# A change to a kernel

A Trainium2 kernel in raw Bass. Each change is traced through the code before it is run; then its result is given, and at the end why.

## The inputs

From the reference program:

~~~python
D_MODEL = 1024
BATCH = 1
SEQ = 512
DEPTH = 2
DEC_BATCH = 8
DEC_SEQ = 8
PAST_LEN = 256
PAGE_SIZE = 128
HEAD_DIM = 64
CONV_K = 4
RMS_EPS = 1e-6
MLP_HIDDEN = 4 * D_MODEL
QUERY_BLOCK = 128
N_AB = (DEPTH + 1) // 2
N_CD = DEPTH // 2
SSM_HEADS = D_MODEL // 64
SSM_HEAD_DIM = 64
SSM_INNER = SSM_HEADS * SSM_HEAD_DIM
SSM_GROUPS = 2
SSM_STATE = 128
SSM_CONV_DIM = SSM_INNER + 2 * SSM_GROUPS * SSM_STATE
SSM_CHUNK = 128
NSA_HEADS = D_MODEL // 64
NSA_KV_HEADS = 2
NSA_REP = NSA_HEADS // NSA_KV_HEADS
NSA_BLOCK = 64
NSA_TOPK = 16
NSA_WINDOW = 512
NSA_CMP_HIDDEN = 256
GDN_HEADS = D_MODEL // 128
GDN_HEAD_DIM = 128
GDN_WIDTH = GDN_HEADS * GDN_HEAD_DIM
GDN_CHUNK = 64
DIL_PATTERNS = ((128, 1), (512, 4), (2048, 16))
DIL_GROUPS = len(DIL_PATTERNS)
DIL_HEADS_PER_GROUP = 8
AB_IN = SSM_INNER + SSM_CONV_DIM + SSM_HEADS + NSA_HEADS * HEAD_DIM + 6 * NSA_KV_HEADS * HEAD_DIM + 3 * NSA_HEADS
AB_MIX = SSM_INNER + NSA_HEADS * HEAD_DIM
NEG = -1e30
~~~

The reference program's inputs, by name, type and shape:

~~~text
x_prompt: float32 [1, 512, 1024]
x_sample: float32 [8, 8, 1024]
cache_ssm_conv: float32 [1, 8, 3, 1536]
state_ssm: float32 [1, 8, 16, 64, 128]
cache_nsa_kv: float32 [1, 20, 128, 4, 2, 64]
cache_nsa_win_kv: float32 [1, 8, 256, 2, 2, 64]
cache_gdn_conv: float32 [1, 8, 3, 3072]
state_gdn: float32 [1, 8, 8, 128, 128]
cache_dil0_kv: float32 [1, 8, 128, 2, 8, 64]
cache_dil1_kv: float32 [1, 8, 256, 2, 8, 64]
cache_dil2_kv: float32 [1, 8, 256, 2, 8, 64]
page_table: int32 [8, 2]
norm_mix_pre: float32 [2, 1024]
norm_mix_post: float32 [2, 1024]
norm_mlp_pre: float32 [2, 1024]
norm_mlp_post: float32 [2, 1024]
mlp_w1: float32 [2, 1024, 4096]
mlp_w2: float32 [2, 4096, 1024]
ab_w_in: float32 [1, 1024, 4416]
ab_w_out: float32 [1, 2048, 1024]
ssm_conv_w: float32 [1, 4, 1536]
ssm_conv_b: float32 [1, 1536]
ssm_dt_bias: float32 [1, 16]
ssm_a_log: float32 [1, 16]
ssm_d: float32 [1, 16]
ssm_norm_w: float32 [1, 1024]
nsa_pe_k: float32 [1, 64, 64]
nsa_pe_v: float32 [1, 64, 64]
nsa_ck_w1: float32 [1, 4096, 256]
nsa_ck_w2: float32 [1, 256, 64]
nsa_cv_w1: float32 [1, 4096, 256]
nsa_cv_w2: float32 [1, 256, 64]
cd_w_in: float32 [1, 1024, 8720]
cd_w_out: float32 [1, 1536, 1024]
gdn_conv_w: float32 [1, 4, 3072]
gdn_dt_bias: float32 [1, 8]
gdn_a_log: float32 [1, 8]
gdn_norm_w: float32 [1, 128]
~~~

## The kernel

This version passes the check below. Parts that the changes do not touch are left out, as marked.

~~~python
from contextlib import ExitStack, contextmanager
import numpy as np
import concourse.bass as bass
from concourse import mybir
F32 = mybir.dt.float32
F32R = mybir.dt.float32r
I32 = mybir.dt.int32
ALU = mybir.AluOpType
ACT = mybir.ActivationFunctionType
AX = mybir.AxisListType
P = 128
D = 1024
KT = D // P
SEQ = 512
NB, NS = 8, 8
TS = NB * NS
NT = SEQ // P
# ... lines 18 to 21 left out
PAST = 256
PAGE = 128
PAGES = 2
HD = 64
EPS = 1e-6
HID = 4 * D
NEG = -1e30
CONVK = 4
SH = 16
SCONV = 1536
NH = 16
REP = 8
# ... lines 34 to 37 left out
DW = DH * HD
# ... lines 39 to 97 left out
    K.at, K.fast = {}, []
# ... lines 99 to 168 left out
    K.chunks = plan
    K.end, K.split_at, K.split_parts = [], [], []
# ... lines 171 to 177 left out
    K.hi_sent = K.lo_sent = 0
# ... lines 179 to 188 left out
    K.short = [K.at["mlp", layer] + n for layer in range(2) for n in range(2, 4 * MLP_ROUNDS)]
    K.high_slot, K.high_free, held = {}, {}, {}
# ... lines 191 to 239 left out
def split_high(K, act, last, part=PRODUCTS):
# ... lines 241 to 285 left out
    act.activation(ss, ss, ACT.Ln, scale=1.0 / n, bias=K.eps[0:ss.shape[0], :]).then_inc(link, 1)
    act.wait_ge(link, 1)
    return act.activation(ss, ss, ACT.Exp, scale=-0.5)
def half_of(b):
    return slice(b * HALF, (b + 1) * HALF)
def first_norm(nc, K, HW, rowp):
# ... lines 292 to 296 left out
    with ExitStack() as ctx:
        def tmp(name, shape, dt=I32):
            return ctx.enter_context(nc.sbuf_tensor(name, shape, dt))
# ... lines 300 to 486 left out
        last = split_products(pe, K.PS[:, 2 * pair + b, 0:HALF],
                              [((wh[:, k, c], wl[:, k, c]), (K.HH[:, k, x], K.HTr[:, k, x])) for k in range(KT)])
    return last
def wide_matmuls(K, pe, W, t, bank, half, ks=range(KT // 2)):
# ... lines 491 to 510 left out
def project(nc, K, name, units, masks=None, sync=None, early=(), ahead=0, wide_ahead=0):
# ... lines 512 to 523 left out
    with stage(nc, f"{name}_act", f"{name}_dve") as (block, act_done, dve_done):
# ... lines 525 to 561 left out
        def evacuate(eng, name_):
            for i, (chunk, mode, at, e, evac) in enumerate(units):
                if name_ == "act" and (i == 0 or units[i - 1][0] != chunk):
                    split_high(K, eng, chunk + 1)
                if e == name_:
                    eng.wait_ge(K.mm, first + i + 1)
                    evac(eng, place[i], at).then_inc(sem[e], 1)
# ... lines 569 to 618 left out
class LevelMasks:
    def __init__(self, nc, ctx):
        self.diff, self.xr, self.fi, self.pi, self.t1, self.t2, self.lo = (
            ctx.enter_context(nc.sbuf_tensor(f"l_{n}", [P, P], I32)) for n in ("diff", "xr", "fi", "pi", "t1", "t2", "lo"))
# ... lines 623 to 643 left out
class DilatedMasks:
    def __init__(self, nc, ctx):
        def tmp(name, shape):
            return ctx.enter_context(nc.sbuf_tensor(f"j_{name}", shape, I32))
# ... lines 648 to 696 left out
    for to, at, n in cols:
# ... lines 698 to 703 left out
        last = pe.transpose(K.PS[:, bank, c * n:(c + 1) * n], rows[0:n, c * P:(c + 1) * P], K.ident[0:n, 0:n])
# ... lines 705 to 710 left out
def project_conv(nc, K, name, first, n_ch, HW, bias, SX, keep, work, state, qk=None, decays=None, ahead=0, levels=None):
# ... lines 712 to 717 left out
    before = K.end[first - 1] if first else 0
# ... lines 719 to 723 left out
    if c:
        U = TT * SH
        dtf, laf, lf, af, ef = (x[:].rearrange("p t h -> p (t h)") for x in (c.dt, c.la, c.dlast, c.acs, c.eacs))
    with stage(nc, f"{name}_raw", f"{name}_kept", f"{name}_tap", f"{name}_conv",
# ... lines 728 to 801 left out
        def _(act):
            if c:
                act.copy(in_halves(c.DTT[:, 0:TOK]), K.PS[0:SH, 6:8, 0:HALF]).then_inc(dt_out, 1)
            for u in range(n_ch):
# ... lines 806 to 829 left out
                if c and u == 1:
                    act.wait_ge(exp_in, 1)
                    act.activation(c.sm[0][:], c.sm[0][:], ACT.Exp, scale=-1.0).then_inc(exp_out, 1)
# ... lines 833 to 850 left out
        def _(dve):
# ... lines 852 to 856 left out
            for u in range(n_ch):
# ... lines 858 to 861 left out
                if c and u == 1:
# ... lines 863 to 865 left out
                    dve.scalar_tensor_tensor(c.sm[0][:], dtf, -1.0, dtf, ALU.mult, ALU.max).then_inc(exp_in, 1)
# ... lines 867 to 909 left out
        last = pe.transpose(K.PS[0:27, 5 + c // 4, (c % 4) * P:(c % 4 + 1) * P], keep[:, c, :], K.ident[:])
    return last
def store_conv_state(K, sp, rows, out_p, out_s, cols):
    for to, at, n in cols:
# ... lines 914 to 916 left out
def units_ahead(K, pe, W, halves, pair=None):
    for at, b in halves:
        last = half_projection(K, pe, W, at, at if pair is None else pair, b)
# ... lines 920 to 924 left out
        last = split_products(pe, K.PS[0:n, bank + b, 0:HALF],
                              [((wh[:, k, :], wl[:, k, :]), (K.HH[:, k, half_of(b)], K.HTr[:, k, half_of(b)])) for k in range(KT)])
# ... lines 927 to 938 left out
def ssm(nc, K, HW, rowp):
    NCH = SCONV // P
    with ExitStack() as ctx:
        def sb(name, shape):
            return ctx.enter_context(nc.sbuf_tensor(name, shape, F32))
# ... lines 944 to 951 left out
        sm = [sb(f"s_sm{i}", [P, TT * SH]) for i in range(3)]
# ... lines 953 to 964 left out
def ssd_tiles(nc, K, SX, Y, dt, la, dlast, acs, eacs, rowp, h0a):
    with ExitStack() as ctx:
        def sb(name, shape):
            return ctx.enter_context(nc.sbuf_tensor(name, shape, F32))
# ... lines 969 to 982 left out
        with ExitStack() as c2:
# ... lines 984 to 987 left out
            with stage(nc, "tr_done", "x_copied", "ul_ready", "yd_ready", "tok_ready", "cb_done", "cb_masked", "r_done", "r_read",
# ... lines 989 to 1100 left out
                def _(act):
# ... lines 1102 to 1107 left out
                    def exps(t, hq):
                        n = 4 * t + hq
                        act.wait_ge(r_read, n + 1)
                        m = M[:, t % 2, 4 * hq:4 * hq + 4, :]
                        act.activation(m, m, ACT.Exp, scale=-1.0).then_inc(m_exp, 1)
                    def decay_masks(t):
                        for hq in range(4):
# ... lines 1115 to 1122 left out
                            act.activation(ehl[:, t % 2, 4 * hq:4 * hq + 4], R[:, :, P - 1], ACT.Exp).then_inc(r_read, 1)
# ... lines 1124 to 1196 left out
def ssd_sample(nc, K, Y, la, eacs, xdw, Btok, H, tmp, h0T, CTm, low, h0, request_state, chunk):
    HP = SH // 2
    GROUPS = 4
    with ExitStack() as ctx:
# ... lines 1201 to 1205 left out
        with stage(nc, "lax_ready", "bm_ready", "turned", "t_copied", "yoff_done", "cd_mm", "cd_ready", "s_mm", "s_read",
# ... lines 1207 to 1212 left out
            def _(act):
                for b in range(NB):
# ... lines 1215 to 1218 left out
                    if b == 0:
                        act.wait_ge(cd_mm, 1)
                        act.activation(cdv[:].rearrange("p q b -> p (q b)"), K.PS[:, 6, 0:HP * NB],
                                       ACT.Exp).then_inc(cd_ready, 1)
            @block.tensor
            def _(pe):
                def turn(b):
                    if b == 0:
                        pe.wait_ge(K.h0_in[0], 32)
                    if b == 1:
                        pe.wait_ge(h_new, 1)
                    if b == 2:
                        pe.wait_ge(K.h0_in[1], 16 * (NB - 2))
                    if b >= 2:
                        pe.wait_ge(t_copied, b - 1)
                    for q in range(HP):
                        last = pe.transpose(turned_at(b)[:, q * P:(q + 1) * P], h0[b][:, q, :], K.ident[:])
                    last.then_inc(turned, 1)
# ... lines 1237 to 1315 left out
def ssm_gate(nc, K, Y, chunk):
    with ExitStack() as ctx:
        SZ = ctx.enter_context(nc.sbuf_tensor("g_SZ", [P, 2, WIDE], F32))
        masks = SampleMasks(nc, ctx, 3, ((0, 1),))
        turn = (NT, *range(NT))
# ... lines 1321 to 1374 left out
def ssm_norm(nc, K, Y, chunk):
    with ExitStack() as ctx:
# ... lines 1377 to 1379 left out
        with stage(nc, "sq_done", "rs_link", "rs_done", "h_ready", "t_done", "yt_copied", "nw_in") as (
# ... lines 1381 to 1388 left out
            def _(act):
# ... lines 1390 to 1392 left out
                for t in range(TT):
                    if t:
                        act.wait_ge(sq_done, t)
                    act.activation(SQ[:], Y[:, t, :], ACT.Square, accum_out=ss[:, t:t + 1]).then_inc(sq_done, 1)
# ... lines 1397 to 1428 left out
SCALE = HD ** -0.5
def nsa(nc, K):
    with ExitStack() as ctx:
        def sb(name, shape):
            return ctx.enter_context(nc.sbuf_tensor(name, shape, F32))
        QT = sb("a_QT", [P, REP, TOK])
        KV = sb("a_KV", [P, TT, 768])
# ... lines 1436 to 1468 left out
        def sync(sp, act_done, dve_done, done_by):
# ... lines 1470 to 1480 left out
            sp.dma_start(K.o_nsa_kv_p[0, 0].rearrange("(t p) k g d -> p t (k g d)", p=P), KV[:, 0:NT, 0:512]).then_inc(K.state_out, 16)
            sp.dma_start(K.o_nsa_kv_s[0].rearrange("b s k g d -> (b s) (k g d)"), KV[0:TS, NT, 0:512]).then_inc(K.state_out, 16)
            sp.dma_start(K.o_nsa_win_p[0, 0].rearrange("(t p) k g d -> p t (k g d)", p=P), KV[:, 0:NT, 512:768]).then_inc(K.state_out, 16)
            for b in range(NB):
                sp.dma_start(K.o_nsa_win_s[0, b, PAST - NS:].rearrange("s k g d -> s (k g d)"),
                             KV[b * NS:(b + 1) * NS, NT, 512:768]).then_inc(K.state_out, 16)
# ... lines 1487 to 1502 left out
def nsa_compress(nc, K, chunk, rows, pe_rows, w2, QT, KV, KTT, KCT, VC, VCZ, PCT, GT):
    R = 2 * RG
    PER = 6
# ... lines 1506 to 1513 left out
    S = work[:, 1024:1536].rearrange("p (t h n) -> p t h n", t=NT, h=NH)
    mx, sm = (work[:, 1536 + 64 * i:1600 + 64 * i].rearrange("p (t h) -> p t h", t=NT) for i in range(2))
    flat = S.rearrange("p t h n -> p (t h) n")
    m2, s2 = mx.rearrange("p t h -> p (t h)"), sm.rearrange("p t h -> p (t h)")
    with stage(nc, "pe_turned", "k_turned", "k_copied", "turned", "t_copied", "hid_silu", "hid_turned", "hid_copied", "out_mm",
# ... lines 1519 to 1525 left out
        def _(act):
# ... lines 1527 to 1533 left out
            act.activation(flat, flat, ACT.Exp, scale=SCALE).then_inc(exp_done, 1)
# ... lines 1535 to 1538 left out
        def _(pe):
# ... lines 1540 to 1548 left out
            def products(kv, c):
                W = chunk_wait(K, pe, chunk + 4 * kv + c)
                for k in range(8 * c, 8 * c + 8):
                    if k % PER == 0 or k == 8 * c:
                        pe.wait_ge(t_copied, kv * NG + k // PER + 1)
# ... lines 1554 to 1606 left out
        def _(dve):
# ... lines 1608 to 1638 left out
            dve.wait_ge(exp_done, 1)
            do(dve.tensor_reduce(s2, flat, AX.X, ALU.add))
            do(dve.reciprocal(s2, s2))
            do(dve.tensor_tensor(sm, sm, GT[:, 0:NT, 0:NH], ALU.mult))
# ... lines 1643 to 1653 left out
                dve.tensor_tensor(VCZ[:, REP * g:REP * (g + 1), :], bc(K.PS[:, 0, g * HD:(g + 1) * HD], 1, REP),
                                  bc(K.SELH[:, REP * g:REP * (g + 1)], 2, HD), ALU.mult)
def request_rows(K, b):
    rows = K.HF[:].rearrange("p k n -> p (k n)")[:, 1024 * b:1024 * (b + 1)] if b < 5 else \
        K.HT[:].rearrange("p k n -> p (k n)")[:, 1024 * (b - 3):1024 * (b - 2)]
    return rows.rearrange("p (j n c) -> p j n c", j=2, n=PAGES)
def request_queries(KV, b):
    return KV[:, b // 2, (b % 2) * P:(b % 2 + 1) * P]
def request_values(KV, b):
    c = (256, 512)[b // 4]
    return KV[0:2 * NS + SBLK, b % 4, c:c + P]
def nsa_prompt(nc, K, QT, KV, KTT, VCZ, PCT, GT, VC, GS):
    units = [(m, i, js) for m in range(REP) for i in range(NT) for js in (((0, 1),) if i < NT // 2 else ((0,), (1,)))]
    N = len(units)
    PER = N // REP
    fronts = [0]
    for _, _, js in units:
        fronts.append(fronts[-1] + 2 * len(js))
# ... lines 1672 to 1682 stand in the diff
            def gate(u, j, g):
                m, i, _ = units[u]
                at = (j + 1) * NH + g * REP + m
                return GT[:, i, at:at + 1]
            def tiles(u):
                return len(units[u][2]) * (units[u][1] + 1)
            def part(u, a):
                L = (units[u][1] + 1) * P
                return slice(a * L, (a + 1) * L)
            @block.sync
            def _(sp):
                for b in range(NB):
                    sp.dma_start(request_rows(K, b)[:, 0], K.past[b, :, 256:512].rearrange("(n p) c -> p n c", p=P))\
                      .then_inc(K.request_in, 16)
                    sp.dma_start(request_rows(K, b)[:, 1], K.nsa_win[0, b].rearrange("(n p) k g d -> p n (k g d)", p=P))\
                      .then_inc(K.request_in, 16)
                for h in range(2):
                    b0, c = 4 * h, (256, 512)[h]
                    sp.dma_start(KV[0:NS, 0:4, c:c + P], K.o_nsa_win_s[0, b0:b0 + 4, PAST - NS:, 1].rearrange("b s g d -> s b (g d)"))                      .then_inc(K.request_in, 16)
                    for b in range(b0, b0 + 4):
                        sp.dma_start(request_values(KV, b)[NS:NS + SBLK], VC[NBLK + SBLK * b:NBLK + SBLK * (b + 1), :])\
                          .then_inc(K.request_in, 16)
                    sp.dma_start(KV[NS + SBLK:2 * NS + SBLK, 0:4, c:c + P],
# ... lines 1706 to 1720 left out
            @block.tensor
            def _(pe):
                def scores(u):
                    m, i, js = units[u]
                    if u >= 2:
                        pe.wait_ge(nm_ready, fronts[u - 1])
                    for a, j in enumerate(js):
                        for g in range(2):
                            r = slice(g * HD, (g + 1) * HD)
                            last = pe.matmul(K.PS[:, 2 * (u % 2) + g, part(u, a)], QT[r, m, i * P:(i + 1) * P],
                                             KTT[r, j, 0:(i + 1) * P], start=True, stop=True, skip_group_check=True)
                    last.then_inc(s_mm, 1)
                def turn(u):
                    pe.wait_ge(p_even, u + 1)
                    pe.wait_ge(p_odd, u + 1)
                    if u:
                        pe.wait_ge(t_act, u)
# ... lines 1738 to 1744 stand in the diff
                    out = [K.PS[g * HD:(g + 1) * HD, 6 + m % 2, :] for g in range(2)]
                    if i == 0:
                        if m >= 2:
                            pe.wait_ge(y_out, m - 1)
                        for g in range(2):
                            pe.matmul(out[g], VCZ[:, g * REP + m, :], PCT[:].rearrange("p t n -> p (t n)"), start=True,
                                      stop=False, skip_group_check=True)
                    pe.wait_ge(t_act, u + 1)
                    pe.wait_ge(t_dve, u + 1)
                    for n in range(tiles(u)):
# ... lines 1755 to 1799 stand in the diff
                for g in range(2):
                    r = slice(g * HD, (g + 1) * HD)
                    for b in range(NB):
                        t0 = SEQ + b * NS
                        pool.tensor_copy(request_queries(KV, b)[r, g * HD:(g + 1) * HD].rearrange("p (i m) -> p i m", i=NS),
                                         QT[r, :, t0:t0 + NS].rearrange("p m i -> p i m"))
            @block.vector
            def _(dve):
                do = Chain(dve, dve_link)
                def front(u):
# ... lines 1810 to 1851 stand in the diff
    SMALL = 2 * NS + SBLK
    FULL = 2 * PAST + SMALL
    cols = (slice(NK + SBLK, FULL), slice(0, NK))
    with ExitStack() as ctx:
        def sb(name, shape):
            return ctx.enter_context(nc.sbuf_tensor(name, shape, F32))
        spare = K.HT[:].rearrange("p k n -> p (k n)")
        KTb = spare[:, 0:8 * P].rearrange("p (s c) -> p s c", s=2)
        PT = spare[:, 8 * P:12 * P].rearrange("p (n c) -> p n c", n=4)
        E = sb("q_E", [P, 4, FULL])
        MK = sb("q_MK", [P, 2 * PAST + NS])
        PTs = sb("q_PTs", [SMALL, P])
        Pc = sb("q_Pc", [P, NB, SBLK])
        mc = sb("q_mc", [P, NB])
        mx = sb("q_mx", [P, NB, 2])
        sm = sb("q_sm", [P, NB, 2])
        with stage(nc, "k_turned", "k_copied", "c_mm", "c_ready", "c_exp", "s_mm", "nm_ready", "exp_done", "p_ready",
                   "turned", "t_copied", "pv_done", "y_out", "dve_link") as (
                block, k_turned, k_copied, c_mm, c_ready, c_exp, s_mm, nm_ready, exp_done, p_ready,
                turned, t_copied, pv_done, y_out, dve_link):
# ... lines 1872 to 1875 left out
            def _(pe):
                def turn_keys(b):
                    if b:
                        pe.wait_ge(k_copied, b)
                    for j in range(2):
                        for n in range(PAGES):
                            c = (2 * j + n) * P
                            last = pe.transpose(K.PS[:, 0, c:c + P], request_rows(K, b)[:, j, n, 0:P], K.ident[:])
                    last.then_inc(k_turned, 1)
                def compressed():
                    for b in range(NB):
                        last = pe.matmul(K.PS[:, 6, 256 + SBLK * b:256 + SBLK * (b + 1)], request_queries(KV, b),
                                         KCT[:, NBLK + SBLK * b:NBLK + SBLK * (b + 1)], start=True, stop=True)
                    last.then_inc(c_mm, 1)
                def scores(b):
                    pe.wait_ge(k_copied, b + 1)
                    if b >= 2:
                        pe.wait_ge(nm_ready, 2 * (b - 1))
                    t0 = SEQ + b * NS
                    for j, (new, old) in enumerate(((0, NS), (PAST, 0))):
                        bank = 2 + 2 * (b % 2) + j
                        pe.matmul(K.PS[:, bank, new:new + NS], request_queries(KV, b), KTT[:, j, t0:t0 + NS], start=True, stop=True)
                        pe.matmul(K.PS[:, bank, old:old + PAST], request_queries(KV, b), KTb[:, b % 2, j * PAST:(j + 1) * PAST],
                                  start=True, stop=True).then_inc(s_mm, 1)
                def values(b):
                    pe.wait_ge(t_copied, 2 * (b + 1))
                    if b:
                        pe.wait_ge(y_out, b)
                    for j in range(2):
                        for n in range(PAGES):
                            for g in range(2):
                                r = slice(g * HD, (g + 1) * HD)
                                pe.matmul(K.PS[r, 7, 0:HD], request_rows(K, b)[:, j, n, P + g * HD:P + (g + 1) * HD],
                                          PT[:, 2 * (1 - j) + n, r], start=(j == 0 and n == 0), stop=False, skip_group_check=True)
                    for g in range(2):
                        r = slice(g * HD, (g + 1) * HD)
                        last = pe.matmul(K.PS[r, 7, 0:HD], request_values(KV, b)[:, r], PTs[:, r], start=False, stop=True, skip_group_check=True)
                    last.then_inc(pv_done, 1)
                def turn(b):
                    pe.wait_ge(p_ready, b + 1)
                    if b:
                        pe.wait_ge(t_copied, 2 * b)
                    for n, o in enumerate((0, P, PAST + SMALL, PAST + SMALL + P)):
                        pe.transpose(K.PS[:, 1, n * P:(n + 1) * P], E[:, b % 4, o:o + P], K.ident[:])
                    pe.transpose(K.PS[0:SMALL, 6, 0:P], E[:, b % 4, PAST:PAST + SMALL], K.ident[:]).then_inc(turned, 1)
# ... lines 1921 to 1933 left out
            def _(act):
# ... lines 1935 to 1940 left out
                for b in range(NB):
# ... lines 1942 to 1945 left out
                    for j in range(2):
                        act.wait_ge(nm_ready, 2 * b + j + 1)
                        act.activation(E[:, b % 4, cols[j]], E[:, b % 4, cols[j]], ACT.Exp, scale=-1.0, bias=mx[:, b, j:j + 1],
                                       accum_out=sm[:, b, j:j + 1]).then_inc(exp_done, 1)
                    if b == 0:
                        act.wait_ge(c_ready, 1)
                        act.activation(Pc[:], Pc[:], ACT.Exp, scale=SCALE).then_inc(c_exp, 1)
            @block.vector
            def _(dve):
                do = Chain(dve, dve_link)
                def front(b):
                    if b >= 4:
                        dve.wait_ge(turned, b - 3)
                    for j in range(2):
                        dve.wait_ge(s_mm, 2 * b + j + 1)
                        dve.tensor_tensor_reduce(E[:, b % 4, cols[j]], K.PS[:, 2 + 2 * (b % 2) + j, 0:NK],
                                                 MK[:, (1 - j) * PAST:(1 - j) * PAST + NK], -SCALE, -NEG, ALU.add, ALU.min,
                                                 mx[:, b, j:j + 1]).then_inc(nm_ready, 1)
# ... lines 1964 to 1975 left out
                def back(b):
                    dve.wait_ge(exp_done, 2 * (b + 1))
                    do(dve.reciprocal(sm[:, b, :], sm[:, b, :]))
                    dve.tensor_copy(E[:, b % 4, NK:NK + SBLK], Pc[:, b, :])
                    for j in range(2):
                        last = dve.tensor_scalar(E[:, b % 4, cols[j]], E[:, b % 4, cols[j]], sm[:, b, j:j + 1], GS[:, b, 1 + j:2 + j],
                                                 ALU.mult, ALU.mult)
                    last.then_inc(p_ready, 1)
                def weights(b):
                    dve.wait_ge(turned, b + 1)
                    if b:
                        dve.wait_ge(pv_done, b)
                    dve.tensor_copy(PT.rearrange("p n c -> p (n c)"), K.PS[:, 1, :]).then_inc(t_copied, 1)
                    dve.tensor_copy(PTs[:], K.PS[0:SMALL, 6, 0:P]).then_inc(t_copied, 1)
                def y(b):
                    t0 = SEQ + b * NS
                    dve.wait_ge(pv_done, b + 1)
                    dve.tensor_copy(K.YT[:, 8:16, t0:t0 + NS], K.PS[:, 7, 0:HD].rearrange("p (i m) -> p m i", i=NS)).then_inc(y_out, 1)
# ... lines 1994 to 2021 left out
def chain_rms(K, act, C, b, n):
    rs = K.PS[:, C.bank + b, 0:HALF]
    act.wait_ge(C.ones, n)
    act.activation(rs, rs, ACT.Ln, scale=1.0 / D, bias=K.eps[:]).then_inc(C.link, 1)
    act.wait_ge(C.link, n)
    act.activation(rs, rs, ACT.Exp, scale=-0.5).then_inc(C.rs, 1)
# ... lines 2028 to 2030 left out
def chain_x(K, dve, C, b, ks, n=None):
# ... lines 2032 to 2051 left out
def chain_add(K, pool, C, b, ks=range(1, KT)):
# ... lines 2053 to 2067 left out
def chain_high(K, act, C, b):
    x = half_of(b)
    for k in range(KT):
        act.wait_ge(C.h, KT * b + k + 1)
        act.copy(K.HH[:, k, x], K.HT[:, k, x]).then_inc(C.hh, 1)
def chain_low(K, pool, C, b):
    x = half_of(b)
    for k in range(KT):
        pool.wait_ge(C.hh, KT * b + k + 1)
        pool.tensor_tensor(K.HTr[:, k, x], K.HT[:, k, x], K.HH[:, k, x].bitcast(F32), ALU.subtract).then_inc(C.hl, 1)
def half_product(K, pe, out, wh, wl, c, b, C=None):
# ... lines 2079 to 2101 left out
def layer_tail(nc, K, layer, parts):
# ... lines 2103 to 2106 left out
    before = K.end[mix - 1]
# ... lines 2108 to 2120 left out
    with ExitStack() as ctx:
        def sb(name, shape, dt=F32):
            return ctx.enter_context(nc.sbuf_tensor(f"lt{layer}_{name}", shape, dt))
# ... lines 2124 to 2126 left out
        K.WX = sb("WX", [P, PRODUCTS * QP], F32R)
        K.WSr, K.WS = high_low("WS", [P, 2, 3, QP])
        AH, ACC = high_low("AH", [P, NA, TOK])
        SSr, SS = high_low("SS", [P, 4, HALF])
        K.SS1, K.SS2 = SS[:, 0:2], SS[:, 2:4]
        SQr, K.SQ2 = high_low("SQ2", [P, 4, HALF])
# ... lines 2133 to 2672 left out
def gdn(nc, K):
    with ExitStack() as ctx:
        def sb(name, shape):
            return ctx.enter_context(nc.sbuf_tensor(name, shape, F32))
# ... lines 2677 to 2683 left out
        K.QE = nc.alloc_sbuf_tensor_at("g_QE", [P, 2, 2, TOK], F32, offset=Q_HOME)
# ... lines 2685 to 2705 left out
def gdn_scalars(nc, K, chunk, C, HW):
    U = TT * GH
    with ExitStack() as ctx:
        def sb(name, shape):
            return ctx.enter_context(nc.sbuf_tensor(name, shape, F32))
        sm = [sb(f"h_sm{i}", [P, U]) for i in range(3)]
# ... lines 2712 to 2716 left out
        turned, cum, total = K.PS[:, 4, 0:2 * U], K.PS[:, 5, 0:U], K.PS[:, 5, U:2 * U]
# ... lines 2718 to 2792 left out
def gdn_norm(nc, K, C, SX, high, N, h0, chunk):
# ... lines 2794 to 2796 left out
    with stage(nc, "squared", "summed", "logged", "rs_ready", "gated", "used") as (
# ... lines 2798 to 2815 left out
        def _(act):
# ... lines 2817 to 2821 left out
            act.activation(RS[:, :, SEQ:TOK], K.PS[:, 3, 0:N * TS].rearrange("p (s n) -> p s n", s=N), ACT.Ln,
                           scale=1.0 / P, bias=K.eps[:]).then_inc(logged, 1)
# ... lines 2824 to 2837 left out
def gdn_pair(nc, K, C, SX, bigs, S, pair, h_base, chunk):
# ... lines 2839 to 2850 left out
        b.TM, b.E, b.DT, b.LT, b.QKD, b.TT = [TM2[:, a]] + [big[:, i, :] for i in range(3, 8)]
# ... lines 2852 to 2855 left out
        b.S = S[:, heads[a], :]
# ... lines 2857 to 2892 left out
    updates, copies = {}, {}
# ... lines 2894 to 2910 left out
    with stage(nc, "pe_0", "pe_1", "act_0", "act_1", "dve_0", "dve_1", "pool_0", "pool_1", "s0_in", "dve_link",
# ... lines 2912 to 3107 left out
        def _(pe):
# ... lines 3109 to 3115 left out
            def turn(out, src, n=TT):
                for t in range(n):
                    last = pe.transpose(tile_(out, t), tile_(src, t), K.ident[:])
                return last
# ... lines 3120 to 3249 left out
OLD = P + PAST + PAST // 2
NEW = DG * TS
def dilated(nc, K):
    HP = DH // 2
    with ExitStack() as ctx:
        def sb(name, shape):
            return ctx.enter_context(nc.sbuf_tensor(name, shape, F32))
        K.MS = sb("MS", [P, OLD])
        K.HM = sb("HM", [P, 2])
# ... lines 3259 to 3268 left out
        V = sb("d_V", [P, TT, DG * DW])
# ... lines 3270 to 3286 left out
def dilated_keys(nc, K, chunk, KD, KS):
# ... lines 3288 to 3294 left out
    with stage(nc, "k_rows", "k_sums", "turned", "k_copied") as (block, k_rows, k_sums, turned, k_copied):
# ... lines 3296 to 3324 left out
        def _(pe):
            def turn(i):
                n = TILES[units[i][1]][1]
                rows_in(pe, i)
                if i >= 2:
                    pe.wait_ge(k_copied, i - 1)
                for h in range(4):
                    last = pe.transpose(K.PS[:, 6 + i % 2, h * P:h * P + n], KS[0:n, i % 4, h * P:(h + 1) * P], K.ident[0:n, 0:n])
                last.then_inc(turned, 1)
# ... lines 3334 to 3361 left out
        def _(dve):
            def sums(i):
# ... lines 3364 to 3375 left out
def dilated_prompt_heads(nc, K, q_tiles, KD, V, spare):
    HP = DH // 2
    units = [(hp, i) for hp in range(HP) for i in range(NT)]
    N = len(units)
# ... lines 3380 to 3382 left out
    PT = spare[:, 0:2048].rearrange("p (s e n c) -> p s e n c", s=4, e=2, n=2)
    MJ2 = K.MJ[:, 256:].rearrange("p (g n) -> p g n", g=2)
    with ExitStack() as ctx:
        nm = ctx.enter_context(nc.sbuf_tensor("f_nm", [P, 3, 2], F32))
        sm = ctx.enter_context(nc.sbuf_tensor("f_sm", [P, 3, 2], F32))
# ... lines 3388 to 3391 left out
        with stage(nc, "s_near", "s_mm", "nm_ready", "exp_done", "p_ready", "turned", "t_out", "pv_done", "y_out",
# ... lines 3393 to 3408 left out
            def _(pe):
                def scores(u):
# ... lines 3411 to 3423 left out
                def turn(t):
                    u, ks, c = turns[t]
                    if c == 0:
                        pe.wait_ge(p_ready, 2 * (u + 1))
                    if t >= 2:
                        pe.wait_ge(t_out, t - 1)
                    for e in range(2):
                        for n in range(len(ks)):
                            o = (2 * e + n) * P
                            last = pe.transpose(K.PS[:, 5 + t % 2, o:o + P], SE[u % 3][:, e, (c + n) * P:(c + n + 1) * P], K.ident[:])
                    last.then_inc(turned, 1)
                def values(t):
                    u, ks, c = turns[t]
                    hp, i = units[u]
                    if i == 0 and c == 0 and hp:
                        pe.wait_ge(y_out, hp)
                    pe.wait_ge(t_out, t + 1)
                    for n, (g, k) in enumerate(ks):
                        for e in range(2):
                            v = g * DW + (2 * hp + e) * HD
                            last = pe.matmul(K.PS[e * HD:(e + 1) * HD, 7, i * P:(i + 1) * P], V[:, k, v:v + HD],
                                             PT[:, t % 4, e, n, :], start=(c + n == 0), stop=(c + n == len(keys(i)) - 1),
                                             skip_group_check=True)
                    last.then_inc(pv_done, 1)
# ... lines 3448 to 3462 left out
            def _(act):
                def exponential(u, e):
                    n = len(keys(units[u][1])) * P
                    act.wait_ge(nm_ready, 2 * u + e + 1)
                    act.activation(SE[u % 3][:, e, 0:n], SE[u % 3][:, e, 0:n], ACT.Exp, scale=-1.0, bias=nm[:, u % 3, e:e + 1],
                                   accum_out=sm[:, u % 3, e:e + 1]).then_inc(exp_done, 1)
                def evacuate(t):
                    m = len(turns[t][1])
                    act.wait_ge(turned, t + 1)
                    if t >= 4:
                        act.wait_ge(pv_done, t - 3)
                    act.copy(PT[:, t % 4, :, 0:m, :], K.PS[:, 5 + t % 2, :].rearrange("p (e n c) -> p e n c", e=2, n=2)[:, :, 0:m, :])\
                       .then_inc(t_out, 1)
# ... lines 3476 to 3487 left out
            def _(dve):
                do = Chain(dve, dve_link)
                def front(u, e):
                    i = units[u][1]
                    lo, hi = max(0, i - 1) * P, (i + 1) * P
                    if e == 0:
                        dve.wait_ge(s_mm, u + 1)
                        if u >= 3:
                            dve.wait_ge(turned, first_turn[u - 2])
                    m = nm[:, u % 3, e:e + 1]
                    do(dve.tensor_tensor_reduce(SE[u % 3][:, e, 0:2 * hi].rearrange("p (g n) -> p g n", g=2), K.PS[:, 2 * e:2 * e + 2, 0:hi],
                                                MJ2[:, :, SEQ - hi:], -SCALE, -NEG, ALU.add, ALU.min, m))
                    dve.tensor_tensor_reduce(SE[u % 3][:, e, 2 * hi:3 * hi - lo], K.PS[:, 4, 256 * e:256 * e + hi - lo],
                                             K.MJ[:, (P if i == 0 else 0):(P if i == 0 else 0) + hi - lo], -SCALE, m, ALU.add, ALU.min, m)\
                       .then_inc(nm_ready, 1)
                def back(u, e):
                    n = len(keys(units[u][1])) * P
                    dve.wait_ge(exp_done, 2 * u + e + 1)
                    do(dve.reciprocal(sm[:, u % 3, e:e + 1], sm[:, u % 3, e:e + 1]))
                    dve.tensor_scalar(SE[u % 3][:, e, 0:n], SE[u % 3][:, e, 0:n], sm[:, u % 3, e:e + 1], None, ALU.mult).then_inc(p_ready, 1)
                def y(hp):
                    dve.wait_ge(pv_done, first_turn[NT * (hp + 1)])
                    dve.tensor_copy(K.YT[:, 8 + hp, 0:SEQ], K.PS[:, 7, :]).then_inc(y_out, 1)
# ... lines 3511 to 3531 left out
def dilated_sample(nc, K, q_tiles, KD, V, spare):
    HP = DH // 2
    GH2 = DG * HP
    E = V[:, 0:NT, :].rearrange("p t c -> p (t c)")[:, 8 * DW:8 * DW + 2 * (OLD + NEW)].rearrange("p (s n) -> p s n", s=2)
    Qz = spare[:, 0:64 * GH2].rearrange("p (s g r) -> p s g r", s=2, r=32)
    PT = spare[:, 64 * GH2:64 * GH2 + OLD].rearrange("p (n r) -> p n r", n=4)
# ... lines 3538 to 3541 left out
    with ExitStack() as ctx:
        mx = ctx.enter_context(nc.sbuf_tensor("v_mx", [P, 2], F32))
        sm = ctx.enter_context(nc.sbuf_tensor("v_sm", [P, 2], F32))
        with stage(nc, "k_turned", "k_copied", "q_ready", "s_mm", "nm_ready", "exp_done", "p_ready", "turned", "t_copied", "tn_copied",
# ... lines 3546 to 3561 left out
            def _(pe):
# ... lines 3563 to 3572 left out
                def scores(b):
# ... lines 3574 to 3586 left out
                def turn(b):
                    pe.wait_ge(p_ready, b + 1)
                    if b:
                        pe.wait_ge(t_copied, b)
                        pe.wait_ge(tn_copied, b)
                    for n in range(4):
                        last = pe.transpose(K.PS[:, 4, n * P:(n + 1) * P], E[:, b % 2, n * P:(n + 1) * P], K.ident[:])
                    last.then_inc(turned, 1)
                    for g in range(DG):
                        last = pe.transpose(K.PS[0:TS, 5, g * P:(g + 1) * P], E[:, b % 2, OLD + g * TS:OLD + (g + 1) * TS], K.ident[:])
                    last.then_inc(turned, 1)
                def values(b):
# ... lines 3599 to 3632 left out
            def _(act):
                for s in range(NB + 1):
# ... lines 3635 to 3647 left out
                    if s < NB:
                        act.wait_ge(nm_ready, s + 1)
                        act.activation(E[:, s % 2, :], E[:, s % 2, :], ACT.Exp, scale=SCALE, bias=mx[:, s % 2:s % 2 + 1],
                                       accum_out=sm[:, s % 2:s % 2 + 1]).then_inc(exp_done, 1)
            @block.vector
            def _(dve):
# ... lines 3654 to 3661 left out
                def front(b):
                    dve.wait_ge(s_mm, b + 1)
                    if b >= 2:
                        dve.wait_ge(turned, 2 * (b - 1))
                    o = (7 - b) * NS
                    new = K.MO[:].rearrange("p g a s -> p g (a s)")[:, :, o:o + TS]
                    dve.tensor_tensor(E[:, b % 2, 0:OLD], K.PS[:, 2, :], K.MS[:], ALU.add)
                    do(dve.tensor_tensor(E[:, b % 2, OLD:].rearrange("p (g n) -> p g n", g=DG),
                                         K.PS[:, 3, 0:NEW].rearrange("p (g n) -> p g n", g=DG), new, ALU.add))
                    do(dve.tensor_reduce(mx[:, b % 2:b % 2 + 1], E[:, b % 2, :], AX.X, ALU.max))
                    dve.tensor_scalar(mx[:, b % 2:b % 2 + 1], mx[:, b % 2:b % 2 + 1], -SCALE, None, ALU.mult).then_inc(nm_ready, 1)
                def back(b):
                    dve.wait_ge(exp_done, b + 1)
                    do(dve.reciprocal(sm[:, b % 2:b % 2 + 1], sm[:, b % 2:b % 2 + 1]))
                    dve.tensor_scalar(E[:, b % 2, :], E[:, b % 2, :], sm[:, b % 2:b % 2 + 1], None, ALU.mult).then_inc(p_ready, 1)
# ... lines 3677 to 3686 left out
                def y(b):
                    t0 = SEQ + b * NS
                    dve.wait_ge(o_turned, b + 1)
                    for e in range(2):
                        r = slice(e * HD, (e + 1) * HD)
                        got = K.PS[r, 7, 0:P].rearrange("p (h x) -> p h x", h=HP)[:, :, 0:2 * NS].rearrange("p h (i e) -> p h i e", e=2)
                        last = dve.tensor_copy(K.YT[r, 8:8 + HP, t0:t0 + NS], got[:, :, :, e])
                    last.then_inc(y_out, 1)
# ... lines 3695 to 3709 left out
def build(nc, K, upto=99):
    SPENT.clear()
    with ExitStack() as ctx:
        def sb(name, shape, dt=F32):
            return ctx.enter_context(nc.sbuf_tensor(name, shape, dt))
        def sem(name):
            return ctx.enter_context(nc.semaphore(name))
        K.n_phys = K.nsa_kv.shape[1]
        K.PS = ctx.enter_context(nc.psum_tensor("PS", [P, 8, 512], F32))
        K.PSF = K.PS[:].rearrange("p b n -> p (b n)")
# ... lines 3720 to 3722 left out
        K.X = sb("X", [P, KT * TP])
        K.XT = K.X[:].rearrange("p (k n) -> p k n", k=KT)
        K.HF, K.HH = sb2("HH", [P, KT, TP])
        K.HT, K.HTr = sb2("HT", [P, KT, TP])
        K.YT, K.YTr = sb2("YT", [P, 16, TP])
        K.WR, K.WRr = sb2("WR", [P, RING, KT * CW])
        K.WH = sb("WH", [P, HIGHS, KT * CW], F32R)
        K.eps = sb("eps", [P, 1])
        K.normT = sb("normT", [P, 8, KT])
        K.ident, K.ones, K.B8, K.CM = (sb(n, [P, P]) for n in ("ident", "ones", "B8", "CM"))
        UN = sb("UN", [P, 2 * TT * P])
        K.U5, K.NM5 = (UN[:, i * TT * P:(i + 1) * TT * P].rearrange("p (t n) -> p t n", t=TT) for i in range(2))
        K.MJ = UN[:]
        K.CV, K.CN = sb("CV", [P, NT, NBLK]), sb("CN", [P, NT, NBLK])
        K.R8, K.SELH = sb("R8", [8, P]), sb("SELH", [P, NH])
        K.SELC, K.SELT = sb("SELC", [P, NB, TS]), sb("SELT", [P, NB])
        K.MO = sb("MO", [P, 3, 15, NS])
        K.w_landed = [sem(f"w_landed{i}") for i in range(RING)]
        K.x_tile = [sem(f"x_tile{t}") for t in range(TT)]
        K.x_in, K.small_in, K.past_in, K.kept, K.state_out, K.weights_in = (
            sem(n) for n in ("x_in", "small_in", "past_in", "kept", "state_out", "weights_in"))
        K.n_weights_in = 0
        K.mm, K.hi, K.lo, K.sums, K.upper_out = (sem(n) for n in ("mm", "hi", "lo", "sums", "upper_out"))
        K.n_upper_out = 0
        K.keys_out = [sem(f"keys_out{i}") for i in range(4)]
        K.request_in = sem("request_in")
        K.h0_in = [sem(f"h0_in{i}") for i in range(2)]
        K.rows_in, K.mlp_in, K.gates_in = sem("rows_in"), sem("nsa_mlp_in"), sem("gates_in")
        K.old_keys, K.old_values = ([sem(f"old_{n}{i}") for i in range(3)] for n in ("keys", "values"))
        K.n_state_out, K.n_keys_out = 0, [0] * 4
        K.issued = 0
        plan_chunks(K)
        K.x_mid = nc.dram_tensor("x_mid", (P, KT, TOK), F32).ap()
        K.table = sb("table", [1, NB * PAGES], I32)
        K.table_in = sem("table_in")
        YTF = K.YT[:].rearrange("p k n -> p (k n)")
        K.conv_rows, K.norm_rows = YTF[:, KT * TP:KT * TP + SCONV], YTF[0:8 * KT, KT * TP + SCONV:KT * TP + SCONV + P]
# ... lines 3760 to 3810 left out
    K = Ctx()
# ... lines 3812 to 3815 left out
     K.gdn_dt_bias, K.gdn_a_log, K.gdn_norm_w) = (i[n] for n in _INS)
    K.dil = (d0, d1, d2)
# ... lines 3818 to 3820 left out
    K.o_dil_p, K.o_dil_s = (p0, p1, p2), (s0, s1, s2)
    K.past = nc.dram_tensor("past_rows", (NB, PAST, 4 * 2 * HD), F32).ap()
    K.gate_rows = nc.dram_tensor("gate_rows", (TS, 3 * NH), F32).ap()
# ... lines 3824 to 3826 left out
~~~

## The check

Each version is built for the chip and then run in the instruction-level simulator with its race detector on. The run must end, and the outputs must be finite and agree with the reference within bounds. A version can fail by a data race, a semaphore race, a deadlock, NaN or inf, wrong values, a read of memory that it has not written, or a refusal by the build. The simulator fills memory that was never written with NaN and refuses most reads of bytes that still belong to an earlier tile.

## Change 1, to the kernel above

~~~diff
--- before.py
+++ after.py
@@ -1672,11 +1672,11 @@
     with ExitStack() as ctx:
         def sb(name, shape):
             return ctx.enter_context(nc.sbuf_tensor(name, shape, F32))
-        E = sb("p_E", [P, 3, 2, SEQ])
+        E = sb("p_E", [P, 4, 2, SEQ])
         MK = sb("p_MK", [P, SEQ])
-        PT = K.HT[:].rearrange("p k n -> p (k n)")[:, 0:2048].rearrange("p (a b t n) -> p a b t n", a=2, b=2, t=NT)
-        mx = sb("p_mx", [P, 3, 2, 2])
-        sm = sb("p_sm", [P, 3, 2, 2])
+        PT = K.HT[:].rearrange("p k n -> p (k n)")[:, 0:4096].rearrange("p (a b t n) -> p a b t n", a=4, b=2, t=NT)
+        mx = sb("p_mx", [P, 4, 2, 2])
+        sm = sb("p_sm", [P, 4, 2, 2])
         with stage(nc, "s_mm", "nm_ready", "exp_done", "r_ready", "p_even", "p_odd", "turned", "t_act", "t_dve", "pv_done",
                    "y_out", "zeroed", "gates_out", "dve_link") as (block, s_mm, nm_ready, exp_done, r_ready, p_even, p_odd, turned, t_act, t_dve,
                                             pv_done, y_out, zeroed, gates_out, dve_link):
@@ -1738,7 +1738,7 @@
                         pe.wait_ge(t_dve, u)
                     for g in range(2):
                         for k in range(tiles(u)):
-                            last = pe.transpose(K.PS[:, 4 + g, k * P:(k + 1) * P], E[:, u % 3, g, k * P:(k + 1) * P], K.ident[:])
+                            last = pe.transpose(K.PS[:, 4 + g, k * P:(k + 1) * P], E[:, u % 4, g, k * P:(k + 1) * P], K.ident[:])
                     last.then_inc(turned, 1)
                 def values(u):
                     m, i, js = units[u]
@@ -1755,45 +1755,53 @@
                         j, k = js[n // (i + 1)], n % (i + 1)
                         for g in range(2):
                             c = 384 + 256 * j + g * HD
-                            last = pe.matmul(out[g][:, i * P:(i + 1) * P], KV[:, k, c:c + HD], PT[:, u % 2, g, n, :],
+                            last = pe.matmul(out[g][:, i * P:(i + 1) * P], KV[:, k, c:c + HD], PT[:, u % 4, g, n, :],
                                              start=False, stop=(i == NT - 1 and j == 1 and k == i), skip_group_check=True)
                     last.then_inc(pv_done, 1)
-                for s in range(N + 3):
+                for s in range(0, N + 4, 2):
                     if s < N:
                         scores(s)
-                    if 2 <= s < N + 2:
+                        scores(s + 1)
+                    if 2 <= s <= N:
                         turn(s - 2)
-                    if s >= 3:
+                    if s >= 4:
+                        values(s - 4)
                         values(s - 3)
+                    if 2 <= s <= N:
+                        turn(s - 1)
             @block.scalar
             def _(act):
                 def evacuate(u):
                     n = tiles(u)
                     act.wait_ge(turned, u + 1)
-                    if u >= 2:
-                        act.wait_ge(pv_done, u - 1)
-                    act.copy(PT[:, u % 2, 0, 0:n, :].rearrange("p k n -> p (k n)"), K.PS[:, 4, 0:n * P]).then_inc(t_act, 1)
-                for u in range(N):
-                    if u >= 3:
-                        evacuate(u - 3)
-                    if u >= 3:
-                        act.wait_ge(p_even, u - 2)
-                        act.wait_ge(p_odd, u - 2)
+                    if u >= 4:
+                        act.wait_ge(pv_done, u - 3)
+                    act.copy(PT[:, u % 4, 0, 0:n, :].rearrange("p k n -> p (k n)"), K.PS[:, 4, 0:n * P]).then_inc(t_act, 1)
+                def exps(u):
+                    if u >= 4:
+                        act.wait_ge(p_even, u - 3)
+                        act.wait_ge(p_odd, u - 3)
                     for a in range(len(units[u][2])):
                         for g in range(2):
                             act.wait_ge(nm_ready, fronts[u] + 2 * a + g + 1)
-                            e = E[:, u % 3, g, part(u, a)]
-                            act.activation(e, e, ACT.Exp, scale=-1.0, bias=mx[:, u % 3, a, g:g + 1],
-                                           accum_out=sm[:, u % 3, a, g:g + 1]).then_inc(exp_done, 1)
-                for u in range(N - 3, N):
-                    evacuate(u)
+                            e = E[:, u % 4, g, part(u, a)]
+                            act.activation(e, e, ACT.Exp, scale=-1.0, bias=mx[:, u % 4, a, g:g + 1],
+                                           accum_out=sm[:, u % 4, a, g:g + 1]).then_inc(exp_done, 1)
+                for s in range(0, N + 2, 2):
+                    if s >= 2:
+                        evacuate(s - 2)
+                    if s < N:
+                        exps(s)
+                        exps(s + 1)
+                    if s >= 2:
+                        evacuate(s - 1)
             @block.gpsimd
             def _(pool):
                 for u in range(N):
                     pool.wait_ge(r_ready, u + 1)
                     for a, j in enumerate(units[u][2]):
-                        e = E[:, u % 3, 0, part(u, a)]
-                        last = pool.tensor_scalar(e, e, sm[:, u % 3, a, 0:1], gate(u, j, 0), ALU.mult, ALU.mult)
+                        e = E[:, u % 4, 0, part(u, a)]
+                        last = pool.tensor_scalar(e, e, sm[:, u % 4, a, 0:1], gate(u, j, 0), ALU.mult, ALU.mult)
                     last.then_inc(p_even, 1)
                 pool.memset(KV[:, 0:4, 0:256], 0.0).then_inc(zeroed, 1)
                 pool.wait_ge(zeroed, 1)
@@ -1810,42 +1818,47 @@
                     i = units[u][1]
                     L = (i + 1) * P
                     dve.wait_ge(s_mm, u + 1)
-                    if u >= 3:
-                        dve.wait_ge(turned, u - 2)
+                    if u >= 4:
+                        dve.wait_ge(turned, u - 3)
                     for a in range(len(units[u][2])):
                         for g in range(2):
-                            dve.tensor_tensor_reduce(E[:, u % 3, g, part(u, a)], K.PS[:, 2 * (u % 2) + g, part(u, a)], MK[:, SEQ - L:],
-                                                     -SCALE, -NEG, ALU.add, ALU.min, mx[:, u % 3, a, g:g + 1]).then_inc(nm_ready, 1)
+                            dve.tensor_tensor_reduce(E[:, u % 4, g, part(u, a)], K.PS[:, 2 * (u % 2) + g, part(u, a)], MK[:, SEQ - L:],
+                                                     -SCALE, -NEG, ALU.add, ALU.min, mx[:, u % 4, a, g:g + 1]).then_inc(nm_ready, 1)
                 def back(u):
                     js = units[u][2]
                     dve.wait_ge(exp_done, fronts[u + 1])
-                    sums = sm[:, u % 3, 0:len(js), :]
+                    sums = sm[:, u % 4, 0:len(js), :]
                     dve.reciprocal(sums, sums).then_inc(r_ready, 1)
                     dve.wait_ge(r_ready, u + 1)
                     for a, j in enumerate(js):
-                        e = E[:, u % 3, 1, part(u, a)]
-                        last = dve.tensor_scalar(e, e, sm[:, u % 3, a, 1:2], gate(u, j, 1), ALU.mult, ALU.mult)
+                        e = E[:, u % 4, 1, part(u, a)]
+                        last = dve.tensor_scalar(e, e, sm[:, u % 4, a, 1:2], gate(u, j, 1), ALU.mult, ALU.mult)
                     last.then_inc(p_odd, 1)
                 def evacuate(u):
                     n = tiles(u)
                     dve.wait_ge(turned, u + 1)
-                    if u >= 2:
-                        dve.wait_ge(pv_done, u - 1)
-                    dve.tensor_copy(PT[:, u % 2, 1, 0:n, :].rearrange("p k n -> p (k n)"), K.PS[:, 5, 0:n * P]).then_inc(t_dve, 1)
+                    if u >= 4:
+                        dve.wait_ge(pv_done, u - 3)
+                    dve.tensor_copy(PT[:, u % 4, 1, 0:n, :].rearrange("p k n -> p (k n)"), K.PS[:, 5, 0:n * P]).then_inc(t_dve, 1)
                 def y(m):
                     dve.wait_ge(pv_done, PER * (m + 1))
                     dve.tensor_copy(K.YT[:, 8 + m, 0:SEQ], K.PS[:, 6 + m % 2, :]).then_inc(y_out, 1)
                 dve.memset(MK[:, 0:SEQ - P], 0.0)
                 do(dve.tensor_copy(MK[:, SEQ - P:], K.CM[:]))
-                for s in range(N + 3):
-                    if s >= 3:
-                        evacuate(s - 3)
+                for s in range(0, N + 2, 2):
                     if s < N:
                         front(s)
-                    if 1 <= s <= N:
-                        back(s - 1)
-                    if s >= PER + 4 and (s - 4) % PER == 0:
-                        y((s - 4) // PER - 1)
+                    if s >= 2:
+                        evacuate(s - 2)
+                    if s < N:
+                        front(s + 1)
+                        back(s)
+                    if s >= 2:
+                        evacuate(s - 1)
+                    if s < N:
+                        back(s + 1)
+                    if s >= PER + 2 and (s - 2) % PER == 0:
+                        y((s - 2) // PER - 1)
                 y(REP - 1)
 def nsa_sample(nc, K, KV, KTT, KCT, GS):
     NK = PAST + NS
~~~

### Trace

1. The diff, hunk by hunk.
 - Allocation: `E` goes from 3 to 4 slots of [2, SEQ]; `mx` and `sm` from 3 to 4 slots; `PT` goes from `K.HT` columns 0:2048 with a=2 to 0:4096 with a=4.
 - `turn`: reads `E[:, u % 4]`, writes banks 4 and 5.
 - PE `values` and loop: `PT[:, u % 4]`; steps of two units; order scores s, s+1, turn s-2, values s-4, s-3, turn s-1.
 - ACT: `evacuate` waits `pv_done` u-3 from u=4; new `exps`; paired loop.
 - Pool: `E` and `sm` use u % 4.
 - DVE: `front` waits `turned` u-3 from u=4; `back` and `evacuate` on four slots; paired loop and `y` timing.

2. Units. For each m, i=0 and i=1 give one unit with js (0,1), while i=2 and i=3 give two units each. So PER=6, N=48, and `fronts` rises 4,4,2,2,2,2 per m. The largest `tiles(u)` is 4 (i=1 gives 2*2, i=3 gives 4), so four tiles per slot still fit NT=4 and one bank of 512.

3. Does the PE loop cover every unit once? `range(0, N + 4, 2)` ends at s=50. Scores run for s=0..46, covering 0..47. Turns run for s=2..48, covering 0..47. Values run for s=4..50, covering 0..47. ACT and DVE run s=0..48, evacuating 0..47. `y` fires at s=8,14,...,44, giving y(0)..y(6), then `y(REP - 1)` gives y(7). Counts agree.

4. Can the new order deadlock? First trips: PE issues scores 0 and 1. DVE runs front 0, front 1, back 0, back 1; ACT runs exps 0 and 1. At s=2, scores(2) needs `nm_ready` 4 and scores(3) needs 8, both given by fronts 0 and 1. turn(0) needs p_even and p_odd 1. DVE does front(2), then evacuate(0) on `turned` 1, front(3), then back(2). ACT evacuates 0, then does exps 2 and 3, which need fronts 2 and 3, and then evacuate(1). PE turn(1) needs `t_act` 1 and `t_dve` 1, both already reachable. DVE evacuate(1) waits for `turned` 2, which needs only those. No cycle.

5. Middle trip s=8. PE: scores 8, 9, turn(6), values 4 and 5, turn(7). DVE: front(8) needs `turned` 5, evacuate(6) needs `turned` 7 and `pv_done` 3 (values(2) at s=6), front(9), back(8), evacuate(7) needs `turned` 8, back(9), then y(0) needs `pv_done` 6, which values(5) gave before turn(7). values(12) comes at s=16 and needs `y_out` 1, long since set. Last trip: turn(46), values 44, 45, turn(47) at s=48; values(47) at s=50, then y(7) on `pv_done` 48. It drains.

6. Are the four slots of `E`, `mx` and `sm` guarded? front(u) overwrites slot u%4 after `dve.wait_ge(turned, u - 3)`, so turn(u-4) has finished. That turn itself waited for p_even and p_odd u-3, so the exponential and both scalings of unit u-4 are finished as well. ACT rewrites `sm` after `p_even` and `p_odd` u-3. Banks 4 and 5 are rewritten only after `t_act` and `t_dve` reach u. Score banks 0..3 are rewritten only after `nm_ready` covers front(u-2). Closed among the compute engines.

7. Are the slots of `PT` guarded among the compute engines? Both copies wait `pv_done >= u - 3`, meaning values(u-4) has finished reading slot u%4. values(u) waits `t_act` and `t_dve` u+1. Closed for those three engines.

8. Who else owns the bytes that `PT` now takes? The slots are 2*4*128 = 1024 fp32 columns each, so slots 0 and 1 stay in `K.HT` columns 0:2048, slot 2 is 2048:3072 and slot 3 is 3072:4096. `request_rows` gives, for b >= 5, `K.HT[:]...[:, 1024 * (b - 3):1024 * (b - 2)]`. For b=5 that is 2048:3072, for b=6 it is 3072:4096, for b=7 it is 4096:5120. The ranges of b=5 and b=6 are exactly `PT` slots 2 and 3.

9. When are those request rows written? In this same stage, the sync block begins with `for b in range(NB):` and issues `sp.dma_start(request_rows(K, b)[:, 0], K.past[...])` and `sp.dma_start(request_rows(K, b)[:, 1], K.nsa_win[...])`, with `.then_inc(K.request_in, 16)`. No wait stands before or between them, so the loads for b=5 and 6 go out at the start of the stage. They were placed beside the old `PT`, which ended at column 2048.

10. Does anything order these DMAs against `PT` slots 2 and 3? ACT evacuate(2) writes slot 2, half b=0 (2048:2560), after only `turned` 3. DVE evacuate(2) writes 2560:3072 after `turned` 3. evacuate(3) does the same in 3072:4096. Their further waits, from u=4, are on `pv_done`. None of the changed lines waits `K.request_in`, and `turned` derives from scores and probabilities, not from these loads. PE `values` reads slots 2 and 3 with waits on `t_act`, `t_dve` and `y_out` alone. The Trainium skill's DMA page says that the ordering an author has for a DMA is its completion semaphore; here nobody on the compute side takes it before writing. The write by DMA and the write by ACT or DVE to the same SBUF bytes are therefore unordered.

11. Could the addresses differ in spite of the numbers? Both expressions rearrange `K.HT[:]` as "p k n -> p (k n)" and slice the same flat axis, on all partitions. `request_rows` is untouched by the diff, and `nsa_sample` still reads it through `turn_keys` and `values`. So the aliasing is real. Beyond the race, requests 5 and 6 would be overwritten by probabilities for the sample stage, giving wrong values too.

12. Space: `E` grows by 2*512*4 = 4096 bytes per partition and `mx` and `sm` by a few words. The other live allocations are partly omitted, so the total cannot be formed; nothing printed shows a refusal. New operands keep engine and memory: Pool still touches only SBUF.

13. Weighing. The pipeline reordering holds, with its waits matching four slots. The widening of `PT` to 4096 columns lands on request rows 5 and 6, loaded in the same stage without any ordering against units 2, 3, 6, 7 and so on. The lack of order exists on every schedule, and the detector should report it before the corrupted outputs are compared. The forecast is a data race in SBUF between the request-row loads and the evacuation into `PT`.

Verdict before the run: it fails with a data race (chance of passing: 3 in 100).

### Result

The version failed with a data race.

~~~text
RaceCondition: Single-core race (core 0)
WRITE(HT) without proper synchronization with prior op WRITE(HT) that updates request_in to 192, but this WRITE only waited on request_in >= 0. The prior op is SDMA packets on HWDGE queue of SP (qSPDynamicHW) engines 0,1,2,3,4,5,6,7,8,9,10,11,12,13,14,15 (#117 on engine 0).
Prior Instruction I-4504 :  SP DMACopy out=[dt.float32@HT_set+2560:[[5120, 128], [256, 2], [1, 256]]] in=[dt.float32@in_cache_nsa_win_kv_set+327680:[[256, 128], [32768, 2], [1, 256]]] queue=qSPDynamicHW mode=Copy oob_is_err=True cce_op=AluOpType.bypass single_packet=False ant_dge_precooked=True  update:S[request_in]+=16
Current Instruction I-6365 : DVE TensorCopy wait:S[turned_4485]>=3 out=[dt.float32@HT_set+2560:[[5120, 128], [1, 384]]] in=[dt.float32@PS_set+2560:[[4096, 128], [1, 384]]]  update:S[t_dve_4485]++1
~~~

## Trying a fix

Steps 8 to 10 found it. I-4504 is the `K.nsa_win` load of request 5 at `HT` column 2560; I-6365 is DVE `evacuate(2)`, after `turned` 3, into `PT` slot 2. `PT` must return to columns 0:2048, with two-slot indices and waits.

~~~diff
--- before.py
+++ after.py
@@ -1675,5 +1675,5 @@
         E = sb("p_E", [P, 4, 2, SEQ])
         MK = sb("p_MK", [P, SEQ])
-        PT = K.HT[:].rearrange("p k n -> p (k n)")[:, 0:4096].rearrange("p (a b t n) -> p a b t n", a=4, b=2, t=NT)
+        PT = K.HT[:].rearrange("p k n -> p (k n)")[:, 0:2048].rearrange("p (a b t n) -> p a b t n", a=2, b=2, t=NT)
         mx = sb("p_mx", [P, 4, 2, 2])
         sm = sb("p_sm", [P, 4, 2, 2])
@@ -1756,5 +1756,5 @@
                         for g in range(2):
                             c = 384 + 256 * j + g * HD
-                            last = pe.matmul(out[g][:, i * P:(i + 1) * P], KV[:, k, c:c + HD], PT[:, u % 4, g, n, :],
+                            last = pe.matmul(out[g][:, i * P:(i + 1) * P], KV[:, k, c:c + HD], PT[:, u % 2, g, n, :],
                                              start=False, stop=(i == NT - 1 and j == 1 and k == i), skip_group_check=True)
                     last.then_inc(pv_done, 1)
@@ -1775,7 +1775,7 @@
                     n = tiles(u)
                     act.wait_ge(turned, u + 1)
-                    if u >= 4:
-                        act.wait_ge(pv_done, u - 3)
-                    act.copy(PT[:, u % 4, 0, 0:n, :].rearrange("p k n -> p (k n)"), K.PS[:, 4, 0:n * P]).then_inc(t_act, 1)
+                    if u >= 2:
+                        act.wait_ge(pv_done, u - 1)
+                    act.copy(PT[:, u % 2, 0, 0:n, :].rearrange("p k n -> p (k n)"), K.PS[:, 4, 0:n * P]).then_inc(t_act, 1)
                 def exps(u):
                     if u >= 4:
@@ -1838,7 +1838,7 @@
                     n = tiles(u)
                     dve.wait_ge(turned, u + 1)
-                    if u >= 4:
-                        dve.wait_ge(pv_done, u - 3)
-                    dve.tensor_copy(PT[:, u % 4, 1, 0:n, :].rearrange("p k n -> p (k n)"), K.PS[:, 5, 0:n * P]).then_inc(t_dve, 1)
+                    if u >= 2:
+                        dve.wait_ge(pv_done, u - 1)
+                    dve.tensor_copy(PT[:, u % 2, 1, 0:n, :].rearrange("p k n -> p (k n)"), K.PS[:, 5, 0:n * P]).then_inc(t_dve, 1)
                 def y(m):
                     dve.wait_ge(pv_done, PER * (m + 1))
~~~

`PT` again ends where request 5 begins, and `evacuate(u)` waits for `values(u - 2)`. In the paired order `values(s - 4)` needs only earlier copies and `values(s - 3)` precedes `turn(s - 1)`, so the tighter waits form no cycle. Four slots of `E`, `mx` and `sm` and the paired loops stay; no space is added. The remaining risk is a second fault in the reordered loops that the race hid. Chance of passing: 91 in 100.

The patched version passed the check.

The run confirms that `PT` on `K.HT` 0:2048 with two slots and `pv_done` waits of `u - 1` removes the race and that the paired loops finish; it was not run on a chip. This cures the fault and gives up the four-slot `PT`. "must return to columns 0:2048" is too strong: extra slots could take their own SBUF tensor, if there is room for it, which the printed lines do not settle. "needs only earlier copies" is false: `values(12)` also waits `y_out` 1, met by then.

## Why change 1 failed

The rule that decides the case is the DMA page's: the ordering a kernel author has for a DMA's landing is its completion semaphore. The overlap itself comes from the code. Before the change the copies into `PT` needed no such wait, because `PT` stopped at column 2048, below request 5. A chip would be harmed too (not run): `nsa_sample` reads request rows that the probabilities have overwritten.

The trace in hindsight. Steps 8 to 10 decided it, by the real cause. Step 10 is false in "DVE evacuate(2) writes 2560:3072": `tiles(2)` is 3, so it writes 2560:2944, the 384 columns of the message. For the same reason its "(2048:2560)" for the ACT copy of unit 2 overstates what is written, 2048:2432, and "evacuate(3) does the same in 3072:4096" overstates: 3072:3456 and 3584:3968. Step 4 is false in "which needs only those": turn(1) also waits `p_even` and `p_odd` 2, which back(1) and Pool give without evacuate(1), so no cycle follows.

The pass of the patched version, with the paired loops and two `PT` slots, supports steps 3 to 5 on deadlock, since its `pv_done` waits are tighter than those traced; the four-slot `PT` order was not run to the end. Step 11's wrong values were not run; the patched version has no such overlap.

To carry over. When a scratch view of a shared tensor is widened, compute its new column range and compare it with every other view of that tensor, including DMA loads issued at the start of the same stage. Where two views overlap, the accesses must be ordered and the older bytes must no longer be needed: here a wait on `request_in` would order the writes but would not keep the request rows.
